# A change to a kernel

A Trainium2 kernel in raw Bass. Each change is traced through the code before it is run; then its result is given, and at the end why.

## The inputs

From the reference program:

~~~python
D_MODEL = 1024
BATCH = 1
SEQ = 256
DEPTH = 2
GRID_W = 64
CTX_LEN = 256
HEAD_DIM = 64
ROPE_BASE = 10000.0
NORM_EPS = 1e-6
NEG_INF = -1e30
Q_BLOCK = 128
DIFF_HEADS = 4
DIFF_WIDTH = DIFF_HEADS * 2 * HEAD_DIM
NA_HEADS = 8
NA_WIDTH = NA_HEADS * HEAD_DIM
NA_MAX_ROWS = 8
NA_COLS = 16
AB_Q_COLS = DIFF_WIDTH + NA_WIDTH
AB_IN = 3 * DIFF_WIDTH + 3 * NA_WIDTH
AB_OUT = DIFF_WIDTH + NA_WIDTH
GQA_HEADS = 16
GQA_KV_HEADS = 4
GQA_GROUP = GQA_HEADS // GQA_KV_HEADS
SWA_WINDOW = 128
C_Q_COLS = GQA_HEADS * HEAD_DIM
C_KV_COLS = GQA_KV_HEADS * HEAD_DIM
C_IN = C_Q_COLS + 2 * C_KV_COLS
FFN_HIDDEN = (8 * D_MODEL + 3 * 256 - 1) // (3 * 256) * 256
N_EVEN = (DEPTH + 1) // 2
N_ODD = DEPTH // 2
DEPTH_2 = 4
N_MIXERS = 3
MEM_LEN = 256
BLOCK = 128
ROPE_THETA = 10000.0
NEG = -1e30
LN_EPS = 1e-5
RMS_EPS = 1e-6
A_HEADS = 16
A_KV_HEADS = 4
A_HEAD_DIM = 64
A_WINDOW = 128
LRU_WIDTH = D_MODEL
LRU_BLOCKS = 4
LRU_BLOCK_W = LRU_WIDTH // LRU_BLOCKS
LRU_CONV = 4
LRU_C = 8.0
def setup_inputs(seed=0):
    out = dict(first_inputs(seed))
    for name, value in second_inputs(seed + 1).items():
        if name != "x":
            out[name + "_2"] = value
    return out
def setup_inputs(seed=0):
    import zlib
    import numpy as np
    out = dict(_drawn_inputs(seed))
    spreads = {}
    factors = {'norm_g': 8.0,
     'diff_lambda': 8.0,
     'diff_sub_g': 8.0,
     'na_rpb': 8.0,
     'attn_sinks': 8.0,
     'final_g': 5.481,
     'a_sinks_2': 7.629,
     'b_conv_b_2': 8.0,
     'b_b_rgate_2': 38.513,
     'b_b_igate_2': 8.0,
     'c_q_norm_2': 8.0,
     'c_kv_norm_2': 8.0,
     'f_conv_b_2': 8.0}
    for name, (base, spread) in spreads.items():
        noise = np.random.default_rng([zlib.crc32(name.encode()), seed]).standard_normal(out[name].shape)
        drawn = base * np.exp(spread * noise) if base else spread * noise
        out[name] = jnp.asarray(drawn.astype(out[name].dtype))
    for name, factor in factors.items():
        out[name] = (out[name] * factor).astype(out[name].dtype)
    return out
~~~

## The kernel

This version passes the check below. Parts that the changes do not touch are left out, as marked.

~~~python
import math
from contextlib import ExitStack
import numpy as np
import concourse.bass as bass
from concourse import mybir
P = 128
T = 256
D = 1024
KD = D // P
UNIT = 1024
UC = UNIT // KD
RING = 6
AHEAD = 4
EARLY = 19
# ... lines 15 to 22 stand in the diff
FAR = 1e30
HD = 64
# ... lines 25 to 37 left out
def head_columns(heads, within, base=0):
# ... lines 39 to 47 left out
    at, n = {}, 0
    for name, size in sizes:
        at[name] = n
# ... lines 51 to 55 left out
def constants():
# ... lines 57 to 60 left out
    half = np.concatenate([inv[:, None] * row, inv[:, None] * col])
# ... lines 62 to 92 left out
    at, n = {}, 0
    for name, size in stages:
        at[name] = n
        n += size
    return at, n
UNITS, N_UNITS = unit_bases()
COLS, N_COLS = column_layout()
class Ledger:
    def __init__(self):
        self.at = {}
# ... lines 103 to 109 left out
        self.at[event] = (name, self.count[name])
        return semaphore, 1
    def when(self, *event):
        if event not in self.at:
            if self.final:
                raise KeyError(event)
            return next(iter(self.semaphores.values())), 1
        name, value = self.at[event]
        return self.semaphores[name], value
def write_program(nc, ins, out, ledger):
# ... lines 120 to 123 left out
    AX = mybir.AxisListType
    mark, when = ledger.mark, ledger.when
    with ExitStack() as ctx:
# ... lines 127 to 134 stand in the diff
        nbias = sb("nbias", 8 * 384)
        scr = sb("scr", 5120)
        ring_at = nc.sbuf_base
        ring = sb("ring", RING * UNIT)
        ring_low = nc.alloc_sbuf_tensor_at("ring_low", [P, RING * UNIT], fp32r, offset=ring_at)
        ring_high = sb("ring_high", RING * UNIT, fp32r)
        hid_high = sb("hid_high", 2 * T, fp32r)
        hid_low = sb("hid_low", 2 * T, fp32r)
        cols = sb("cols", N_COLS)
# ... lines 144 to 150 left out
        small = sb("small", 96)
# ... lines 152 to 158 left out
        banks = [ctx.enter_context(nc.psum_tensor(f"bank{b}", [P, 512], fp32)) for b in range(8)]
        semaphores = {}
        def sem(name):
            semaphores[name] = ctx.enter_context(nc.semaphore(name))
            return semaphores[name]
        loaded = [sem(f"unit_loaded_{s}") for s in range(RING)]
        first_columns_loaded = sem("first_columns_loaded")
        ident_loaded = sem("ident_loaded")
        unit_high = sem("unit_high")
        unit_ready = sem("unit_ready")
        unit_used = sem("unit_used")
        columns_loaded = sem("columns_loaded")
        consts_loaded = sem("consts_loaded")
        x_loaded = [sem("first_x_loaded"), sem("second_x_loaded")]
        bias_loaded = sem("bias_loaded")
        mem_loaded = sem("mem_loaded")
        proj_ready = sem("proj_ready")
        stats_ready = sem("stats_ready")
        rot_ready = sem("rot_ready")
        scores_ready = sem("scores_ready")
        probs_t_ready = sem("probs_t_ready")
# ... lines 180 to 185 stand in the diff
        dve_step = sem("dve_step")
        conv_base = sem("conv_base")
        conv_step = sem("conv_step")
        tanh_ready = sem("tanh_ready")
        glu_half = sem("glu_half")
        hid_value = sem("hid_value")
        hid_rounded = sem("hid_rounded")
        hid_ready = sem("hid_ready")
        stored = sem("stored")
        ledger.begin(semaphores)
# ... lines 196 to 204 stand in the diff
            return qt[:, 2 * T * k:2 * T * (k + 1)]
        def K2(k):
# ... lines 207 to 215 left out
        def const(name, n, at=0):
# ... lines 217 to 226 left out
        def unit(u, at, n):
            a = UNIT * (u % RING) + at
            return ring_high[:, a:a + n], ring_low[:, a:a + n]
        def whole(buffer, u):
            return buffer[:, UNIT * (u % RING):UNIT * (u % RING + 1)]
# ... lines 232 to 236 left out
            return gains[:, at:at + 1]
        def mem_k(k):
# ... lines 239 to 255 stand in the diff
            return banks[4 + j][:, :]
        def bank_tile(m):
# ... lines 258 to 266 left out
        def sm(base, i, n=1):
# ... lines 268 to 270 left out
        def item(heads, nk, tiles, stream, dv, diff=None):
# ... lines 272 to 358 left out
        def four(base, s, n=4):
            at = base + 4 * (s % 4)
            return soft[:, at:at + n]
        def one(base, s, a, i):
            at = base + 4 * (s % 4) + 2 * i + a
# ... lines 364 to 372 stand in the diff
            return dict(tiles=[2 * (n % 2), 2 * (n % 2) + 1], stream=n // 2)
        def diff_out(h, s, i):
# ... lines 375 to 390 left out
        def ada_fill(plan, slot):
# ... lines 392 to 394 left out
            return plan["groups"][n], UNITS[plan["units"]] + 4 * n, stage
        FFNS = ["ffn_x0", "ffn_c0", "ffn_x1"] + [f"f{l}" for l in range(LAYERS2)]
        def ffn_base(name):
# ... lines 398 to 403 stand in the diff
                stream = ins["units"]
                def load(u):
                    if u >= RING:
                        sp.wait_ge(unit_used, u + 1 - RING)
                    sp.dma_start(whole(ring, u), stream[u]).then_inc(loaded[u % RING], 16)
                def load_columns(c0, c1, semaphore):
                    sp.dma_start(cols[:, c0:c1], ins["cols"][:, c0:c1]).then_inc(semaphore, 16)
                def load_consts(c0, c1, semaphore):
                    sp.dma_start(consts[:, c0:c1], ins["consts"][:, c0:c1]).then_inc(semaphore, 16)
                def load_x(half):
                    a = KD * T * half
                    sp.dma_start(xt[:, a:a + KD * T], ins["x"][:, a:a + KD * T]).then_inc(x_loaded[half], 16)
# ... lines 416 to 446 left out
            def _(pe):
                reader = {}
                state = {"owed": 0}
                def claim(b):
                    if b in reader:
                        pe.wait_ge(*when(*reader.pop(b)))
# ... lines 453 to 458 left out
                def product(out, w, x, start, stop, **more):
                    first = pe.matmul(out, w[0], x[0], start=start, stop=False, **more)
                    pe.matmul(out, w[0], x[1], start=False, stop=False, **more)
                    return first, pe.matmul(out, w[1], x[0], start=False, stop=stop, **more)
                def wait_high(u):
                    pe.wait_ge(unit_high, u + 1)
                def product_high(out, w, x, start):
                    first = pe.matmul(out, w[0], x[0], start=start, stop=False)
                    pe.matmul(out, w[0], x[1], start=False, stop=False)
                    return first
                def product_low(out, w, x, stop):
                    return pe.matmul(out, w[1], x[0], start=False, stop=stop)
                def project(st, u0, n_tiles, src, n, depth=KD, ready=None, base=0, per_unit=1, after=None, first=0,
                            bank=lambda m: m % 4):
                    width = P * per_unit
                    opened = first
                    if ready and per_unit == 1:
                        opened = min(3, n_tiles)
                        for k in range(depth):
                            pe.wait_ge(*when(*ready(k)))
                            for m in range(opened):
# ... lines 480 to 482 left out
                                one, mm = product(banks[m][:, 0:n], unit(u0 + m, k * width, P), src(k), k == 0,
# ... lines 484 to 650 left out
                def stats_summed(st, n=T, b=7, behind=KD - 1, total=None):
                    squares = banks[b][:, 2 * T - n:2 * T]
                    last = KD - 1
                    def after(m):
                        if m < behind:
                            return
                        claim(b)
                        pe.wait_ge(*when(st, "sqsum"))
                        pe.matmul(squares, ones[:, :], sums[:, 2 * T - n:2 * T] if total is None else total,
                                  start=True, stop=False,
                                  skip_group_check=True)
                        pe.wait_ge(*when(st, "sq", last))
                        pe.matmul(squares, ones[:, :], (sq if n == T else sq2)(last), start=False, stop=True,
                                  skip_group_check=True).then_inc(*mark(stats_ready, st, "stats"))
                        reader[6] = (st, "sqsum")
                        reader[b] = (st, "statsread")
                    return after
                def attention(st, items, needs, ada=None, behind=None, values_need=()):
# ... lines 669 to 741 left out
                        for o in range(len(d["tiles"])):
# ... lines 743 to 751 left out
                        for o, h in enumerate(d["tiles"]):
# ... lines 753 to 762 left out
                    for s in range(last + 1):
# ... lines 764 to 778 left out
                        values(s)
# ... lines 780 to 811 stand in the diff
                            one, mm = product(banks[mo // 2][:, T * (mo % 2):T * (mo % 2) + T], unit(u, P * mo, P),
                                              hid_split(t), first and mo % 2 == 0, last, skip_group_check=True)
                            if mo == 0:
                                one.then_inc(unit_used, 1)
# ... lines 816 to 846 stand in the diff
                def first_ada(g, part=range(4)):
# ... lines 848 to 875 left out
                          behind=lambda: values_ab(range(14, 16), bank=lambda n: n - 8), values_need=[("ab", "vout", 15)])
# ... lines 877 to 884 stand in the diff
                            rotate(k, 0, 2)
# ... lines 886 to 900 left out
                pe.wait_ge(*when("n10", "h", KD - 1))
# ... lines 902 to 909 left out
                attention("at1", gqa_items(512, band_masks, False, COLS["sinks_c"]), lambda s: c_needs if s == 0 else [],
                          ada=ADA1, behind=lambda: values_c(range(2, 4), bank=lambda n: n + 4),
# ... lines 912 to 918 stand in the diff
                for l in range(LAYERS2):
                    xin = lambda k: X(k, 0)
                    xready = (lambda k: ("last1", "x", k)) if l == 0 else (lambda k, l=l: (f"ln{l - 1}2", "x", k))
# ... lines 922 to 935 left out
                    elif kind == 1:
                        st = f"b{l}"
                        project(st + "u", UNITS[st + "_u"], 8, split(0), T, ready=xready)
                        for n in range(16):
# ... lines 940 to 945 left out
                            for k in range(2):
                                if g == 0:
                                    pe.wait_ge(*when(st, "usplit", 2 * (m // 2) + k))
                                one, mm = product(banks[b][:, 0:T],
# ... lines 950 to 958 left out
                    else:
# ... lines 960 to 964 left out
                        project(st + "uq", UNITS[st + "_uq"], 12, split(0), T, depth=3, per_unit=2,
                                ready=lambda k: (st + "cq", "h", k),
                                after=lambda m: rotate(st + "uq", m - 1) if m > 8 else None)
                        up = lambda k: split(0)(4 + k)
                        project(st + "uk", UNITS[st + "_ukv"], 8, up, T, depth=2, per_unit=4,
                                ready=lambda k: (st + "ckv", "h", k),
                                after=lambda m: rotate(st + "uq", 11) if m == 0 else None)
                        def behind(st=st):
                            for n in range(4):
# ... lines 974 to 976 left out
                                for k in range(2):
                                    one, mm = product(banks[4 + n][:, :], tokens(0)(4 + k, t), unit(u, 512 * k, 512),
# ... lines 979 to 994 left out
                    attention(f"x{l}t", mem_items(), needs,
                              behind=lambda l=l: project(f"x{l}q", UNITS[f"x{l}_q"], 8, split(0), T, first=6,
                                                         bank=lambda m: m))
# ... lines 998 to 1004 stand in the diff
                fed = [0]
                def feed(u, ahead=AHEAD):
                    while fed[0] < min(u + ahead, N_UNITS):
                        v = fed[0]
                        act.wait_ge(loaded[v % RING], 16 * (v // RING + 1))
                        act.activation(whole(ring_high, v), whole(ring, v), ACT.Copy).then_inc(unit_high, 1)
# ... lines 1011 to 1018 left out
                def context_half(st, tiles, dst, u0, scale=1.0):
                    for m in tiles:
                        feed(u0 + m)
                        act.wait_ge(*when(st, "proj", m))
                        act.activation(dst(m)[:, T:2 * T], banks[m % 4][:, T:2 * T], ACT.Copy, scale=scale
                                       ).then_inc(*mark(act_done, st, "half", m))
# ... lines 1025 to 1027 left out
                def high_of(st, event, src, s=0, tiles=KD, at=0):
                    for k in range(tiles):
                        act.wait_ge(*when(st, event, k))
# ... lines 1031 to 1037 stand in the diff
                    act.activation(ada_rows[0:4, :], banks[b][0:4, :], ACT.Copy).then_inc(*mark(act_done, "ada_rows", l, g))
                def ada_cols_out(l, g, b=7):
# ... lines 1040 to 1044 left out
                def squares(st, src, tiles=KD, u0=None):
                    for k in range(tiles):
# ... lines 1047 to 1049 left out
                        act.activation(sq(k), src(k), ACT.Square).then_inc(*mark(act_done, st, "sq", k))
# ... lines 1051 to 1090 left out
                def attention(st, items, ada=None, late=None, behind=None):
# ... lines 1092 to 1094 left out
                    turn = turn_plan(items, SUB_TURNS if st == "at0" else [])
# ... lines 1096 to 1111 left out
                    def out_pt(s, a):
                        d = items[s]
                        for n, (aa, blocks) in enumerate(fulls(d)):
                            if aa == a and on_scalar(d, n):
                                act.wait_ge(*when(st, "pt", s, n))
                                act.activation(probs_t(n, 0, P * len(blocks)), banks[turn[s, n]][:, 0:P * len(blocks)],
                                               ACT.Copy).then_inc(*mark(act_done, st, "ptout", s, n))
                    def out_high(s):
# ... lines 1120 to 1126 stand in the diff
                            act.wait_ge(*when("sub", "a", m, h))
                            for i in range(2):
                                a = act.activation(o_sb(s, T + P * i, P), diff_out(h, m, i), ACT.Square,
                                                   accum_out=sub_col(SS, h, m, i))
                            a.then_inc(*mark(act_done, "sub", "ss", m, h))
                    def sub_scale(n):
                        d = diff_pair(n)
                        act.wait_ge(*when("sub", "rstd"))
                        for h in d["tiles"]:
                            for i in range(2):
                                x = diff_out(h, d["stream"], i)
                                a = act.activation(x, x, ACT.Identity, scale=sub_col(SR, h, d["stream"], i))
# ... lines 1139 to 1145 stand in the diff
                            group, u, stage = ada_fill(ada, slot)
                            if stage < 3:
# ... lines 1148 to 1158 left out
                    for s in range(last + 1):
# ... lines 1160 to 1179 left out
                        if st == "at0" and s == SUB_ROOT:
                            act.wait_ge(*when("sub", "var"))
                            act.activation(soft[:, SR:SR + 16], soft[:, SS:SS + 16], ACT.Sqrt
                                           ).then_inc(*mark(act_done, "sub", "root"))
# ... lines 1184 to 1187 left out
                def ffn(name, aside=None):
                    base = ffn_base(name)
                    u0 = UNITS[name]
# ... lines 1191 to 1233 stand in the diff
                        if aside:
                            aside(n)
                    fed[0] = u0 + 3 * FT + AHEAD - 1
# ... lines 1237 to 1286 left out
                squares_both("f0", u0=UNITS["ab_out"])
                root("f0", 2 * T)
                shifted("f00", 0, 3, 0)
# ... lines 1290 to 1296 stand in the diff
                        shifted("n10", 1, 0, 0, range(4, KD))
                ffn("ffn_c0", aside=early_n10)
# ... lines 1299 to 1323 left out
                for l in range(LAYERS2):
# ... lines 1325 to 1330 left out
                    elif kind == 1:
# ... lines 1332 to 1345 left out
                        for n in range(16):
                            g, m = recurrent_gate(n)
                            dst = qt[:, T * m:T * (m + 1)] if g == 0 else kt[:, 2048 + T * m:2048 + T * (m + 1)]
# ... lines 1349 to 1419 left out
            def _(dve):
# ... lines 1421 to 1594 left out
                def attention(st, items, ada=None, behind=None):
# ... lines 1596 to 1598 left out
                    turn = turn_plan(items, SUB_TURNS if st == "at0" else [])
# ... lines 1600 to 1650 left out
                    def normalise(s):
# ... lines 1652 to 1656 left out
                        if d["diff"]:
# ... lines 1658 to 1665 left out
                            j.then_inc(*mark(dve_done, "sub", "a", m, h))
# ... lines 1667 to 1674 left out
                    def out_low(s):
# ... lines 1676 to 1689 stand in the diff
                        for a in range(2):
# ... lines 1691 to 1693 left out
                    for s in range(last + 1):
# ... lines 1695 to 1708 left out
                        if st == "at0" and s == SUB_ROOT - 1:
                            dve.wait_ge(*when("sub", "ss", 1, 3))
                            dve.tensor_scalar(soft[:, SS:SS + 16], soft[:, SS:SS + 16], 1.0 / P, EPS_RMS, ALU.mult, ALU.add
                                              ).then_inc(*mark(dve_done, "sub", "var"))
                        if st == "at0" and s == SUB_ROOT:
                            dve.wait_ge(*when("sub", "root"))
                            dve.reciprocal(soft[:, SR:SR + 16], soft[:, SR:SR + 16]
                                           ).then_inc(*mark(dve_done, "sub", "rstd"))
# ... lines 1717 to 1720 left out
                        modulations(*ada_fill(ada, 5 * last + 5)[0])
# ... lines 1722 to 1762 stand in the diff
                        if aside:
                            aside(n)
                def modulations(l, g):
# ... lines 1766 to 1769 left out
                    dst = mods[:, 96 * l + 8 * g:96 * l + 8 * (g + 1)].rearrange("p (m s) -> p m s", s=2)
# ... lines 1771 to 1774 left out
                def gains_of(l, which, k0=0, k1=KD):
                    dve.wait_ge(*when("mods", l, 1 + (k1 - 1) // 4 + 1 + 6 * which))
                    scale = mods[:, 96 * l + 16 * (1 + 3 * which):96 * l + 16 * (2 + 3 * which)]
# ... lines 1778 to 1889 left out
                def other_stream(n):
# ... lines 1891 to 1894 left out
                    scaled("f01", 0, 1, 1, 3, at=T, tiles=range(4 * n, 4 * n + 4))
                ffn("ffn_x0", aside=other_stream)
                gated_ffn("n10", "ffn_x0", 0, 0)
# ... lines 1898 to 1904 stand in the diff
                        scaled("n10", 1, 0, 0, 0, tiles=range(4, KD))
                ffn("ffn_c0", aside=early_n10)
# ... lines 1907 to 1950 left out
                for l in range(LAYERS2):
# ... lines 1952 to 1962 left out
                    elif kind == 1:
# ... lines 1964 to 1998 left out
                                              ).then_inc(*mark(dve_done, st, "value", j))
# ... lines 2000 to 2006 stand in the diff
                                dve.wait_ge(*when(st, "gateout", 8 + m))
# ... lines 2008 to 2090 left out
SUB_TURNS = [11, 12, 13, 14]
# ... lines 2092 to 2094 left out
def columns_units(w, cols=UC):
    return [tiles_of(w[:, c:c + cols]) for c in range(0, w.shape[1], cols)]
def ffn_units(gate, up, down):
# ... lines 2098 to 2106 stand in the diff
        out += [tiles_of(w[:w.shape[0] // 2, c:c + T]), tiles_of(w[w.shape[0] // 2:, c:c + T])]
    return out
def ada_units(w):
    return [tiles_of(w[T * e:T * (e + 1), c:c + 512]) for c in range(0, w.shape[1], 512) for e in range(4)]
def weight_units(x):
# ... lines 2112 to 2156 left out
    stream = np.zeros((N_UNITS, P, UNIT), np.float32)
    for name, at in UNITS.items():
        for i, part in enumerate(parts.get(name, [])):
# ... lines 2160 to 2187 left out
def kernel(**inputs):
# ... lines 2189 to 2201 left out
    for final in (False, True):
        ledger.final = final
        nc = bacc.Bacc("TRN2", target_bir_lowering=False, num_devices=1)
        ins = {n: nc.dram_tensor(f"in_{n}", a.shape, mybir.dt.float32, kind="ExternalInput").ap()
# ... lines 2206 to 2211 left out
~~~

## The check

Each version is built for the chip and then run in the instruction-level simulator with its race detector on. The run must end, and the outputs must be finite and agree with the reference within bounds. A version can fail by a data race, a semaphore race, a deadlock, NaN or inf, wrong values, a read of memory that it has not written, or a refusal by the build. The simulator fills memory that was never written with NaN and refuses most reads of bytes that still belong to an earlier tile. The race detector takes semaphore waits and drains, with what follows from them, as order. Queue order serves between TensorE's matmuls and transposes, except in the row-tile case below; on another engine it does not order a compute instruction's write after an earlier compute instruction's read, whatever the distance. It also counts as data races, when nothing orders them, two engines on one PSUM bank and 32-partition quadrant, reads included; two matmuls from different row tiles of one tiling mode into one bank and quadrant; and two Pool instructions in which different Q7 cores both read or both write the same 16 partitions, the cores being counted from each operand's start partition. A wait on an engine's compute instruction covers its earlier compute instructions. Most reads of SBUF or PSUM bytes last written under another tensor's name are refused, padding included.

## Change 1, to the kernel above

~~~diff
--- before.py
+++ after.py
@@ -15,8 +15,8 @@
 FF = 2816
 FT = FF // P
 BODY = 4
-LOOPS = (FT - 2) // BODY - 1
-PEELED = range(2 + BODY * LOOPS, FT)
+LOOPS = (FT - 3) // BODY
+PEELED = range(3 + BODY * LOOPS, FT)
 N_COND = P + 4 * (KD - 1)
 EPS_RMS = 1e-6
 EPS_LN = 1e-5
@@ -127,8 +127,7 @@
         def sb(name, cols, dt=fp32):
             return ctx.enter_context(nc.sbuf_tensor(name, [P, cols], dt))
         xt = sb("xt", 8 * 2 * T)
-        high = sb("high", 8 * 2 * T, fp32r)
-        low = sb("low", 8 * 2 * T, fp32r)
+        rounded = sb("rounded", 8 * 4 * T, fp32r)
         qt = sb("qt", 8 * 2 * T)
         kt = sb("kt", 8 * 2 * T)
         vt = sb("vt", 4 * D)
@@ -180,6 +179,7 @@
         attn_ready = sem("attn_ready")
         out_t_ready = sem("out_t_ready")
         gu_ready = sem("gu_ready")
+        whole_ready = sem("whole_ready")
         y_ready = sem("y_ready")
         act_done = sem("act_done")
         dve_done = sem("dve_done")
@@ -196,9 +196,11 @@
         def X(k, s, n=T):
             return xt[:, 2 * T * k + T * s:2 * T * k + T * s + n]
         def hi(k, s, n=T):
-            return high[:, 2 * T * k + T * s:2 * T * k + T * s + n]
+            return rounded[:, 4 * T * k + T * s:4 * T * k + T * s + n]
         def lo(k, s, n=T):
-            return low[:, 2 * T * k + T * s:2 * T * k + T * s + n]
+            return rounded[:, 4 * T * k + 2 * T + T * s:4 * T * k + 2 * T + T * s + n]
+        def hi_lo(k, s):
+            return rounded[:, 4 * T * k:4 * T * (k + 1)].rearrange("p (e c) -> p e c", e=2)[:, :, T * s:T * (s + 1)]
         def split(s, n=T):
             return lambda k: (hi(k, s, n), lo(k, s, n))
         def Q2(k):
@@ -239,17 +241,15 @@
             return X(k, 1)
         def mem_v(tile, c0, c1):
             return nbias[:, D * tile + c0:D * tile + c1]
-        def hid(n):
-            return banks[7][:, T:2 * T]
+        def hid(conv):
+            return banks[7][:, T:2 * T] if conv else banks[7][:, 0:T]
         def hid_split(n):
             a = T * (n % 2)
             return hid_high[:, a:a + T], hid_low[:, a:a + T]
         def tanh_buf(n, conv):
-            return banks[6][:, 0:T] if conv else qt[:, 1024 + T * (n % 2):1024 + T * (n % 2) + T]
-        def glu_buf(n, conv):
-            return banks[7][:, 0:T] if conv else qt[:, 1536 + T * (n % 2):1536 + T * (n % 2) + T]
-        def conv_buf(n, half):
-            return qt[:, 2048 + 512 * (n % 2) + T * half:2048 + 512 * (n % 2) + T * half + T]
+            return qt[:, 1024 + T * (n % 2):1024 + T * (n % 2) + T] if conv else banks[7][:, T:2 * T]
+        def glu_buf(n):
+            return qt[:, 1536 + T * (n % 2):1536 + T * (n % 2) + T]
         def pair(buffer, j, at=0):
             return buffer[:, at + 2 * T * j:at + 2 * T * (j + 1)]
         def pair_bank(j):
@@ -364,9 +364,10 @@
             return soft[:, at:at + 1]
         def turned(slot):
             return scr[:, 4096 + T * (slot % 4):4096 + T * (slot % 4) + T]
-        def tiles_in(buffer, d):
+        def tiles_in(part, d):
             t, n, s = d["tiles"][0], len(d["tiles"]), d["stream"]
-            return buffer[:, :].rearrange("p (k c) -> p k c", c=2 * T)[:, t:t + n, T * s:T * (s + 1)]
+            at = T * s + (2 * T if part == "low" else 0)
+            return rounded[:, :].rearrange("p (k c) -> p k c", c=4 * T)[:, t:t + n, at:at + T]
         def in_bank(b, n):
             return banks[b][:, 0:T * n].rearrange("p (k c) -> p k c", c=T)
         def diff_pair(n):
@@ -398,6 +399,16 @@
             return FT * FFNS.index(name)
         def conv_index(name):
             return FFNS.index(name) - 3
+        def down_unit(t):
+            return 6 + 3 * t if t < FT - 2 else 2 * FT + t
+        def whole_of(n, half, conv):
+            if half and not conv:
+                return banks[7][:, 0:T]
+            return qt[:, 2048 + 512 * (n % 2) + T * half:2048 + 512 * (n % 2) + T * half + T]
+        def conv_of(half):
+            return banks[6 + half][:, 0:T]
+        def gate_bank(n):
+            return 0 if n == 1 else 4
         with nc.Block() as block:
             @block.sync
             def _(sp):
@@ -780,32 +791,31 @@
                         fill(5 * s + 4)
                     out_t(last)
                     fill(5 * last + 5)
-                def ffn(name, src, ready, aside=None):
+                def ffn(name, stream, ready, aside=None):
                     u0, base = UNITS[name], ffn_base(name)
                     assert state["owed"] == 1
-                    claim(4)
-                    claim(5)
                     def gate_unit(t):
-                        return u0 + 3 * t - 1 - (1 if t == FT - 1 else 0)
-                    def down_unit(t):
-                        return u0 + (3 * t + 4 if t < FT - 3 else 3 * FT - (FT - t))
+                        return u0 + (2 * t if t < 3 else 3 * t - 2)
+                    def both_of(b):
+                        return banks[b][:, :].rearrange("p (e c) -> p e c", e=2)
+                    def taken(r, t, half):
+                        pe.wait_ge(whole_ready, r * (2 * BODY) + (2 * (base + t) + 1 + half))
                     def gate_up(r, t, halves=(0, 1)):
-                        if t >= 2:
-                            pe.wait_ge(hid_ready, r * BODY + (base + t - 1))
                         for half in halves:
-                            u = gate_unit(t) + half
-                            out = banks[4 + t % 2][:, T * half:T * (half + 1)]
+                            u, b = gate_unit(t) + half, gate_bank(t) + half
+                            if t >= 2:
+                                taken(r, t - 1 if t > 2 else 0, half)
                             pe.wait_ge(unit_high, r * (3 * BODY) + (u + 1))
                             for k in range(KD):
-                                one = product_high(out, unit(u, k * P, P), src(k), k == 0)
+                                one = pe.matmul(both_of(b), unit(u, k * P, P)[0], hi_lo(k, stream), start=(k == 0), stop=False)
                                 if k == 0:
                                     one.then_inc(unit_used, 1)
                             pe.wait_ge(unit_ready, r * (3 * BODY) + (u + 1))
                             for k in range(KD):
-                                mm = product_low(out, unit(u, k * P, P), src(k), k == KD - 1)
-                        mm.then_inc(gu_ready, 1)
+                                mm = product_low(banks[b][:, 0:T], unit(u, k * P, P), (hi(k, stream),), k == KD - 1)
+                            mm.then_inc(gu_ready, 1)
                     def down(r, t, first=False, last=False):
-                        u = down_unit(t)
+                        u = u0 + down_unit(t)
                         pe.wait_ge(unit_ready, r * (3 * BODY) + (u + 1))
                         pe.wait_ge(hid_ready, r * BODY + (base + t + 1))
                         for mo in range(KD):
@@ -816,31 +826,36 @@
                             if last and mo % 2 == 1:
                                 mm.then_inc(*mark(y_ready, name, "y", mo // 2))
                                 reader[mo // 2] = (name, "zpair", mo // 2)
+                    opened = (4, 5, 0)
+                    for b in opened:
+                        claim(b)
                     for k in range(KD):
                         pe.wait_ge(*when(*ready(k)))
-                        for m in range(3):
+                        for m, b in enumerate(opened):
                             if k == 0:
                                 wait_unit(u0 + m)
-                            one, mm = product(banks[4 + m // 2][:, T * (m % 2):T * (m % 2) + T], unit(u0 + m, k * P, P),
-                                              src(k), k == 0 and m != 1, k == KD - 1, skip_group_check=True)
+                            one = pe.matmul(both_of(b), unit(u0 + m, k * P, P)[0], hi_lo(k, stream), start=(k == 0), stop=False)
+                            mm = product_low(banks[b][:, 0:T], unit(u0 + m, k * P, P), (hi(k, stream),), k == KD - 1)
                             if (k == 0 and m == 0) or (k == KD - 1 and m):
                                 one.then_inc(unit_used, 1)
-                            if k == KD - 1 and m == 1:
+                            if k == KD - 1:
                                 mm.then_inc(gu_ready, 1)
+                    for b in (1, 2, 3):
+                        claim(b)
                     gate_up(0, 1, halves=[1])
-                    for b in range(4):
-                        claim(b)
+                    gate_up(0, 2)
+                    taken(0, 1, 1)
                     down(0, 0, first=True)
                     if aside:
                         aside(KD - 1)
                     with pe.Fori(0, LOOPS) as r:
-                        for t in range(2, 2 + BODY):
+                        for t in range(3, 3 + BODY):
                             gate_up(r, t)
-                            down(r, t - 1)
+                            down(r, t - 2)
                     for t in PEELED:
                         gate_up(0, t)
-                        if t < FT - 2:
-                            down(0, t - 1)
+                        if t < FT - 1:
+                            down(0, t - 2)
                     for t in range(FT - 3, FT):
                         down(0, t, last=(t == FT - 1))
                     state["owed"] = 1
@@ -877,8 +892,8 @@
                 project("ab_out", UNITS["ab_out"], 8, split(0, 2 * T), 2 * T,
                         ready=lambda k: ("sub", "done", 2 + k // 2) if k < 4 else ("at0", "o", 8 + k),
                         after=stats_summed("f0", n=2 * T))
-                ffn("ffn_x0", split(0), lambda k: ("f00", "h", k))
-                ffn("ffn_c0", split(1), lambda k: ("f01", "h", k), aside=stats_summed("n10", b=6))
+                ffn("ffn_x0", 0, lambda k: ("f00", "h", k))
+                ffn("ffn_c0", 1, lambda k: ("f01", "h", k), aside=stats_summed("n10", b=6))
                 def turn_behind(q, k):
                     def after(m):
                         if m == 0:
@@ -912,7 +927,7 @@
                           values_need=[("c_v", "vout", 3)])
                 project("c_out", UNITS["c_out"], 8, split(0), T, ready=lambda k: ("at1", "o", k),
                         after=stats_summed("f10"))
-                ffn("ffn_x1", split(0), lambda k: ("f10", "h", k))
+                ffn("ffn_x1", 0, lambda k: ("f10", "h", k))
                 project("mem", UNITS["mem"], 8, split(0), T, ready=lambda k: ("mem", "h", k))
                 stats("last1")
                 project_v("mem", UNITS["mem"] + 8, 4, tokens(0), 2)
@@ -998,7 +1013,7 @@
                     project(f"x{l}o", UNITS[f"x{l}_out"], 8, split(0), T,
                             ready=lambda k, l=l: (f"x{l}t", "o", k // 2),
                             after=stats_tokens(f"ln{l}1", xin))
-                    ffn(f"f{l}", split(0), lambda k, l=l: (f"ln{l}1", "x", k))
+                    ffn(f"f{l}", 0, lambda k, l=l: (f"ln{l}1", "x", k))
                     stats_ffn(f"ln{l}2", xin)
             @block.scalar
             def _(act):
@@ -1031,7 +1046,7 @@
                         act.activation(hi(at + k, s), src(k), ACT.Copy).then_inc(*mark(act_done, st, "high", k))
                 def pair_high(st, j):
                     act.wait_ge(*when(st, "value", j))
-                    act.activation(tiles_in(high, dict(tiles=[2 * j, 2 * j + 1], stream=1)), in_bank(4 + j, 2), ACT.Copy
+                    act.activation(tiles_in("high", dict(tiles=[2 * j, 2 * j + 1], stream=1)), in_bank(4 + j, 2), ACT.Copy
                                    ).then_inc(*mark(act_done, st, "yhigh", j))
                 def ada_rows_out(l, g, b=7):
                     act.wait_ge(*when("ada", l, g))
@@ -1120,7 +1135,7 @@
                         d = items[s]
                         if not d["diff"]:
                             act.wait_ge(*when(st, "ot", s))
-                            act.activation(tiles_in(high, d), in_bank(turn[s, "ot"], len(d["tiles"])), ACT.Copy
+                            act.activation(tiles_in("high", d), in_bank(turn[s, "ot"], len(d["tiles"])), ACT.Copy
                                            ).then_inc(*mark(act_done, st, "ohigh", s))
                         else:
                             h, m = d["diff"]
@@ -1139,7 +1154,7 @@
                         a.then_inc(*mark(act_done, "sub", "scaled", n))
                     def sub_high(n):
                         act.wait_ge(*when("sub", "ot", n))
-                        act.activation(tiles_in(high, diff_pair(n)), in_bank(turn["sub", n], 2), ACT.Identity,
+                        act.activation(tiles_in("high", diff_pair(n)), in_bank(turn["sub", n], 2), ACT.Identity,
                                        scale=small[:, 1:2]).then_inc(*mark(act_done, "sub", "high", n))
                     def ada_rest(slot):
                         if ada_fill(ada, slot):
@@ -1191,43 +1206,44 @@
                     assert fed[0] == u0 + AHEAD - 1
                     feed(u0, AHEAD + 1)
                     act.activation(var[:, 8:9], mean_of[:, 0:1], ACT.Tanh)
-                    def tile(r, n, fed_ahead=False):
-                        b = banks[4 + n % 2]
-                        def feed_tile(units):
-                            for e in units:
-                                u = u0 + 3 * n + e
-                                act.wait_ge(loaded[u % RING], r * (48 * BODY // RING) + 16 * (u // RING + 1))
-                                act.activation(whole(ring_high, u), whole(ring, u), ACT.Copy).then_inc(unit_high, 1)
-                        act.wait_ge(gu_ready, r * BODY + (base + n + 1))
+                    def tile(r, n):
+                        def feed_unit(e):
+                            u = u0 + e
+                            act.wait_ge(loaded[u % RING], r * (48 * BODY // RING) + 16 * (u // RING + 1))
+                            act.activation(whole(ring_high, u), whole(ring, u), ACT.Copy).then_inc(unit_high, 1)
+                        coming = [5, 6] if n == 0 else [7, 8] if n == 1 else [3 * n + 3, 3 * n + 4, 3 * n + 5]
                         if name[0:3] == "ffn":
-                            act.activation(tanh_buf(n, False), b[:, 0:T], ACT.Tanh, scale=0.5).then_inc(tanh_ready, 1)
-                            if not fed_ahead:
-                                feed_tile([4])
+                            act.wait_ge(whole_ready, r * (2 * BODY) + (2 * (base + n) + 1))
+                            act.activation(tanh_buf(n, False), whole_of(n, 0, False), ACT.Tanh, scale=0.5
+                                           ).then_inc(tanh_ready, 1)
+                            feed_unit(coming[0])
                         else:
                             l = conv_index(name)
-                            for half in range(2):
+                            def first_tap(half):
                                 w = COLS["f_conv_w"] + (3 * l + 2) * 2 * FT + FT * half + n
                                 bb = COLS["f_conv_b"] + l * 2 * FT + FT * half + n
-                                act.activation(conv_buf(n, half), b[:, T * half:T * (half + 1)], ACT.Identity,
+                                act.wait_ge(whole_ready, r * (2 * BODY) + (2 * (base + n) + 1 + half))
+                                act.activation(conv_of(half), whole_of(n, half, True), ACT.Identity,
                                                scale=cols[:, bass.ds(r * BODY + w, 1)],
                                                bias=cols[:, bass.ds(r * BODY + bb, 1)]).then_inc(conv_base, 1)
-                            if not fed_ahead:
-                                feed_tile([4])
-                            act.wait_ge(conv_step, r * (4 * BODY) + (4 * (FT * l + n) + 3))
-                            act.activation(tanh_buf(n, True), conv_buf(n, 0), ACT.Tanh, scale=0.5).then_inc(tanh_ready, 1)
-                        feed_tile([5])
-                        if n == FT - 1:
-                            act.wait_ge(unit_used, u0 + 3 * FT - 2)
+                            first_tap(0)
+                            feed_unit(coming[0])
+                            act.wait_ge(conv_step, r * (4 * BODY) + (4 * (FT * l + n) + 2))
+                            act.activation(tanh_buf(n, True), conv_of(0), ACT.Tanh, scale=0.5).then_inc(tanh_ready, 1)
+                            first_tap(1)
+                        feed_unit(coming[1])
+                        if n >= 2:
+                            act.wait_ge(unit_used, r * (3 * BODY) + (u0 + down_unit(n - 2) + 1))
                         act.wait_ge(hid_value, r * BODY + (base + n + 1))
-                        act.activation(hid_split(n)[0], hid(n), ACT.Copy).then_inc(hid_rounded, 1)
-                        if n < FT - 1:
-                            feed_tile([6])
-                    for n in range(2):
-                        tile(0, n, fed_ahead=n == 0)
+                        act.activation(hid_split(n)[0], hid(name[0:3] != "ffn"), ACT.Copy).then_inc(hid_rounded, 1)
+                        if n >= 2:
+                            feed_unit(coming[2])
+                    for n in range(3):
+                        tile(0, n)
                         if aside:
                             aside(n)
                     with act.Fori(0, LOOPS) as r:
-                        for n in range(2, 2 + BODY):
+                        for n in range(3, 3 + BODY):
                             tile(r, n)
                     for n in PEELED:
                         tile(0, n)
@@ -1290,7 +1306,7 @@
                 ffn("ffn_x0", aside=lambda n: shifted("f01", 0, 3, 1, range(4 * n, 4 * n + 4)) if n < 2 else None)
                 squares("n10", lambda k: X(k, 0))
                 def early_n10(n):
-                    if n == 1:
+                    if n == 2:
                         root("n10")
                         shifted("n10", 1, 0, 0, range(0, 4))
                     elif n == PEELED[0]:
@@ -1676,14 +1692,14 @@
                         d = items[s]
                         if not d["diff"]:
                             dve.wait_ge(*when(st, "ohigh", s))
-                            dve.tensor_tensor(tiles_in(low, d), in_bank(turn[s, "ot"], len(d["tiles"])),
-                                              tiles_in(high, d).bitcast(fp32), ALU.subtract
+                            dve.tensor_tensor(tiles_in("low", d), in_bank(turn[s, "ot"], len(d["tiles"])),
+                                              tiles_in("high", d).bitcast(fp32), ALU.subtract
                                               ).then_inc(*mark(dve_done, st, "o", s))
                     def sub_low(n):
                         d = diff_pair(n)
                         dve.wait_ge(*when("sub", "high", n))
-                        dve.scalar_tensor_tensor(out=tiles_in(low, d), in0=in_bank(turn["sub", n], 2),
-                                                 scalar=small[:, 1:2], in1=tiles_in(high, d).bitcast(fp32),
+                        dve.scalar_tensor_tensor(out=tiles_in("low", d), in0=in_bank(turn["sub", n], 2),
+                                                 scalar=small[:, 1:2], in1=tiles_in("high", d).bitcast(fp32),
                                                  op0=ALU.mult, op1=ALU.subtract
                                                  ).then_inc(*mark(dve_done, "sub", "done", n))
                     for s in range(ahead):
@@ -1722,41 +1738,55 @@
                 def ffn(name, aside=None):
                     base = ffn_base(name)
                     def tile(r, n):
-                        b = banks[4 + n % 2]
-                        if name[0:3] == "ffn":
-                            g, u = b[:, 0:T], b[:, T:2 * T]
-                        else:
-                            g, u = conv_buf(n, 0), conv_buf(n, 1)
+                        conv = name[0:3] != "ffn"
+                        wholes = [whole_of(n, half, conv) for half in range(2)]
+                        def add_halves(half):
+                            b = banks[gate_bank(n) + half]
+                            dve.wait_ge(gu_ready, r * (2 * BODY) + (2 * (base + n) + 1 + half))
+                            dve.tensor_reduce(wholes[half], b[:, :].rearrange("p (e c) -> p c e", e=2), AX.X, ALU.add
+                                              ).then_inc(whole_ready, 1)
+                        def taps(half):
                             l = conv_index(name)
                             cb = FT * l
-                            dve.wait_ge(conv_base, r * (2 * BODY) + (2 * (cb + n) + 2))
+                            dve.wait_ge(conv_base, r * (2 * BODY) + (2 * (cb + n) + 1 + half))
                             for tap in (1, 0):
-                                for half in range(2):
-                                    w = COLS["f_conv_w"] + (3 * l + tap) * 2 * FT + FT * half + n
-                                    lag = 2 - tap
-                                    if tap == 0:
-                                        dve.wait_ge(conv_step, r * (4 * BODY) + (4 * (cb + n) + 1 + half))
-                                    dst = conv_buf(n, half)
-                                    dve.scalar_tensor_tensor(out=dst[:, lag:T], in0=b[:, T * half:T * half + T - lag],
-                                                             scalar=cols[:, bass.ds(r * BODY + w, 1)], in1=dst[:, lag:T],
-                                                             op0=ALU.mult, op1=ALU.add).then_inc(conv_step, 1)
-                            dve.wait_ge(conv_step, r * (4 * BODY) + (4 * (cb + n) + 4))
-                        dve.wait_ge(tanh_ready, r * BODY + (base + n + 1))
-                        conv = name[0:3] != "ffn"
-                        dve.scalar_tensor_tensor(out=glu_buf(n, conv), in0=tanh_buf(n, conv), scalar=1.0, in1=g, op0=ALU.add,
-                                                 op1=ALU.mult).then_inc(glu_half, 1)
+                                w = COLS["f_conv_w"] + (3 * l + tap) * 2 * FT + FT * half + n
+                                lag = 2 - tap
+                                if tap == 0:
+                                    dve.wait_ge(conv_step, r * (4 * BODY) + (4 * (cb + n) + 2 * half + 1))
+                                dst = conv_of(half)
+                                dve.scalar_tensor_tensor(out=dst[:, lag:T], in0=wholes[half][:, 0:T - lag],
+                                                         scalar=cols[:, bass.ds(r * BODY + w, 1)], in1=dst[:, lag:T],
+                                                         op0=ALU.mult, op1=ALU.add).then_inc(conv_step, 1)
+                        def gate(g):
+                            dve.wait_ge(tanh_ready, r * BODY + (base + n + 1))
+                            dve.scalar_tensor_tensor(out=glu_buf(n), in0=tanh_buf(n, conv), scalar=1.0, in1=g,
+                                                     op0=ALU.add, op1=ALU.mult).then_inc(glu_half, 1)
+                        add_halves(0)
+                        if conv:
+                            taps(0)
+                            add_halves(1)
+                            gate(conv_of(0))
+                            taps(1)
+                            dve.wait_ge(conv_step, r * (4 * BODY) + (4 * (FT * conv_index(name) + n) + 4))
+                            u = conv_of(1)
+                        else:
+                            gate(wholes[0])
+                            add_halves(1)
+                            u = wholes[1]
+                            dve.wait_ge(whole_ready, r * (2 * BODY) + (2 * (base + n) + 2))
                         dve.wait_ge(glu_half, r * BODY + (base + n + 1))
-                        dve.scalar_tensor_tensor(out=hid(n), in0=glu_buf(n, conv), scalar=0.5, in1=u, op0=ALU.mult,
+                        dve.scalar_tensor_tensor(out=hid(conv), in0=glu_buf(n), scalar=0.5, in1=u, op0=ALU.mult,
                                                  op1=ALU.mult).then_inc(hid_value, 1)
                         h, l_ = hid_split(n)
                         dve.wait_ge(hid_rounded, r * BODY + (base + n + 1))
-                        dve.tensor_tensor(l_, hid(n), h.bitcast(fp32), ALU.subtract).then_inc(hid_ready, 1)
-                    for n in range(2):
+                        dve.tensor_tensor(l_, hid(conv), h.bitcast(fp32), ALU.subtract).then_inc(hid_ready, 1)
+                    for n in range(3):
                         tile(0, n)
                         if aside:
                             aside(n)
                     with dve.Fori(0, LOOPS) as r:
-                        for n in range(2, 2 + BODY):
+                        for n in range(3, 3 + BODY):
                             tile(r, n)
                     for n in PEELED:
                         tile(0, n)
@@ -1898,7 +1928,7 @@
                 for k in range(KD):
                     gather("n10", k)
                 def early_n10(n):
-                    if n == 1:
+                    if n == 2:
                         norm("n10", D, EPS_RMS, b=6)
                         scaled("n10", 1, 0, 0, 0, tiles=range(0, 4))
                     elif n == PEELED[0]:
@@ -2000,7 +2030,7 @@
                         def pair_low(j):
                             d = dict(tiles=[2 * j, 2 * j + 1], stream=1)
                             dve.wait_ge(*when(st, "yhigh", j))
-                            dve.tensor_tensor(tiles_in(low, d), in_bank(4 + j, 2), tiles_in(high, d).bitcast(fp32),
+                            dve.tensor_tensor(tiles_in("low", d), in_bank(4 + j, 2), tiles_in("high", d).bitcast(fp32),
                                               ALU.subtract).then_inc(*mark(dve_done, st, "y", j))
                         for j in range(4):
                             for m in (2 * j, 2 * j + 1):
@@ -2098,9 +2128,9 @@
     g, u = columns_units(gate), columns_units(up)
     d = [down[P * t:P * (t + 1)] for t in range(FT)]
     out = [g[0], u[0]]
-    for t in range(1, FT - 1):
-        out += [g[t], u[t], d[t - 1]]
-    return out[:-1] + [g[FT - 1], u[FT - 1]] + d[FT - 3:]
+    for t in range(1, FT):
+        out += [g[t], u[t]] + ([d[t - 2]] if 1 < t < FT - 1 else [])
+    return out + d[FT - 3:]
 def value_units(w):
     out = []
     for c in range(0, w.shape[1], T):
~~~

### Trace

1. Hunks in order.
- `LOOPS = (FT - 3) // BODY`, with `PEELED` from `3 + BODY * LOOPS`.
- `high` and `low` merge into `rounded`; `hi`, `lo`, `hi_lo` and `tiles_in` index it.
- New semaphore `whole_ready`.
- `hid`, `tanh_buf`, `glu_buf`, `whole_of` and `conv_of` are placed in `qt` and banks 6 and 7. `down_unit` moves out of PE's `ffn` with a new formula, and `gate_bank` is new.
- PE `ffn`: 512-column high products, tile 1 in banks 0 and 1, `down` two tiles behind, two `gu_ready` per tile.
- ACT `ffn`: new feed order, tanh and first taps read `whole_of`. The `early_n10` hook moves to n = 2.
- DVE `ffn`: `add_halves`, `taps`, `gate`.
- `ffn_units` reorders the stream. The other hunks adapt calls.

2. Loop constants. FT = 22. The old `LOOPS` is 20//4 - 1 = 4 and the new one 19//4 = 4. `PEELED` becomes 19..21. Trips cover tiles 3..18. Left-out loaders that might use `LOOPS` see the same 4, and 12 units per trip still divides by RING 6.

3. Stream order. `ffn_units` yields g0 u0 g1 u1, g2 u2 d0, ..., g20 u20 d18, g21 u21, d19 d20 d21: 66 units. `gate_unit` gives 0, 2, 4, 7, ..., 58, 61. `down_unit` gives 6 for tile 0, 60 for 18, and 63, 64, 65 for 19..21. PE consumes 0, 1, 2 (interleaved), 3, 4, 5, 6, then 7, 8, 9, and so on; the peel takes 55, 56, 57, 58, 59, 60, 61, 62, 63, 64, 65. Both agree.

4. `rounded` layout. It has 8*1024 columns, equal to the two old buffers together. `hi(k,s)` starts at 1024k + 256s and `lo` 512 later. `hi_lo` views e = 2 with step 512 and slices 256s, so it names exactly those bytes. `split(0, 2 * T)` still finds 512 contiguous columns. `tiles_in` adds 512 for low. Widths match.

5. PE arithmetic. `both_of(b)` receives w_high*x_high and w_high*x_low over 512 columns, one bank; the low product adds w_low*x_high to columns 0..255. Summing the halves gives the former three products. `start` at k = 0 clears the whole bank's bits. Do the interleaved opening groups clear each other? They use banks 4, 5 and 0, so no. `stop` covers only columns 0..255: the Trainium skill's PSUM page says last_mm has no observable effect and describes the zero region as the whole bank. How the group check treats this is not printed, so it remains a small uncertainty.

6. Bank reuse on PE. Tile 2 rewrites 4 and 5 after `taken(0, 0, half)`, that is `whole_ready` at least 2*base+1 and 2*base+2, raised by the reductions that read those banks. Tile 3 waits for tile 2; at r = 1 the value grows by 8, which is tile 6. Tile 1 occupies 0 and 1; does `down(0, 0, first=True)` overwrite it too soon? `taken(0, 1, 1)` waits for both reductions. Claims of 4, 5, 0 precede opening; 1, 2, 3 follow before their first write.

7. `gu_ready` order: g0, u0, g1 from the opening, then u1, then two per tile. DVE waits 2*(base+n)+1+half, with 8 per trip. Exact.

8. Feed and ring. Before tile 0 units 0..4 are fed. Tile 0 feeds 5, 6; tile 1 feeds 7, 8; tile 2 feeds 9, 10, 11; tile 21 feeds 66, 67, 68, matching `fed[0] = u0 + 3 * FT + AHEAD - 1` = u0+69. `load(u)` needs `unit_used` at least u-5. With one increment owed, the count reaches u0+v at unit v's first matmul (in the opening, at k = 7 for v = 1, 2), when unit v-1 is finished. Unit 3n+3 needs count 3n-2, gate n's first matmul, already done; 3n+4 needs 3n-1, its second half, which needs only reductions of tile n-1; 3n+5 needs 3n, the first matmul of `down(n-2)`. No wait turns back on itself.

9. Can the new `unit_used` wait on ACT deadlock? For n = 2 it asks u0+7: unit 7's first matmul, gate 3. That needs `whole_ready` of tile 2 half 0 and unit 7, fed in tile 1. For n = 20 it asks u0+61, gate 21, fed in tile 19. For n = 21 it asks u0+64, the first matmul of `down(20)`, which needs `hid_ready` of tile 20 and unit 64, fed in tile 20. All precede it. It also protects `hid_split(n)` from `down(n-2)`, and DVE inherits that through `hid_rounded`.

10. Plain path, bank 7. Columns 256..511 hold tanh, columns 0..255 hold the up half and then hid. Could ACT write tanh of n+1 while DVE subtracts tile n? ACT waits `whole_ready` from `add_halves(0)` of n+1, issued on DVE after that subtract, so the wait covers it. DVE's own rewrite of columns 0..255 follows `tanh_ready`, which carries the same order back, so the read-before-write question on DVE closes. ACT returns to the bank only after `hid_value`, and DVE subtracts after `hid_rounded`.

11. Plain path, data. The gate half is written to `qt` by DVE, then read by ACT after `whole_ready` and by DVE after `tanh_ready`, which follows it. The up half gets the explicit wait for 2*(base+n)+2. The in-place hid uses identical addresses. Each DVE operation has at most one PSUM tensor input, and PSUM outputs are fp32.

12. Convolution path. ACT writes bank 6 after `whole_ready`; DVE taps wait `conv_base` 2n+1, then `conv_step` 4n+1; ACT tanh waits 4n+2. DVE reads bank 6 in `gate` only after `tanh_ready`. ACT's `first_tap(1)` writes bank 7 while DVE may reduce bank 5 or read bank 6, different banks. DVE reaches bank 7 after `conv_base` 2n+2, then waits 4n+3 and 4n+4. Increments are in the order half 0 tap 1, tap 0, half 1 tap 1, tap 0, matching `2 * half + 1`. The next tile's ACT write of bank 6 waits on a later DVE reduction, which covers `gate`.

13. Reuse of `qt`. `whole_of` alternates 2048..2559 and 2560..3071, within 4096 columns. Tile n+2 overwrites after `glu_half`, `conv_step` and `hid_rounded` waits that cover the readers, DVE's own included. The plain path newly occupies 2048..3071; the places of `sq` and `sums` are left out, so a clash there cannot be tested.

14. The `early_n10` move. PE's `aside(KD - 1)` now follows gate 2 and `down(0,0)`. With the old n = 1 hook, DVE would wait for statistics before tile 2; PE needs only tiles 0 and 1 for `down`, and the new n = 2 hook is later still. Gate 3, which ACT tile 2 needs, does not depend on the norm. Bank 6 is free in the plain path, and stream 0 writes do not meet stream 1 reads.

15. Leaving. The last `down` waits `hid_ready` 21, which covers ACT and DVE in banks 6 and 7; `hid_ready` and `hid_value` keep one count per tile.

16. No fault follows from the printed lines. The riskiest new access is the shared use of bank 7 columns 0..255 for up half and hid; it closes at ACT's `whole_ready` wait before tanh and DVE's `tanh_ready` wait. The remaining doubt is the group check and the hidden `qt` users. The forecast is a pass.

Verdict before the run: it passes the check (chance of passing: 76 in 100).

### Result

The version passed the check. It also gave the right result on a Trainium2 chip.

## Why change 1 passed

A near version failed with a data race:

~~~text
PsumBankConflict: PSUM bank conflict (core 0): PE WRITE(bank6) and the earlier DVE WRITE(bank6) both use PSUM bank 6, partitions 0-31, and nothing orders them: the earlier instruction is DVE instruction #565 and engine PE is only synchronized with DVE instructions through #561.
Prior Instruction I-20066 : DVE TensorReduce wait:S[gu_ready]>=49 out=[dt.float32@bank6_set:[[512, 128], [1, 256]]] in=[dt.float32@bank4_set:[[512, 128], [1, 256], [256, 2]]] op=AluOpType.add axis=AxisListType.X  update:S[whole_ready]++1
[cut]
~~~

From that version to this one (the hunks that bear on the fault; 8 others are left out):

~~~diff
--- before.py
+++ after.py
@@ -404,6 +402,10 @@
         def down_unit(t):
             return 6 + 3 * t if t < FT - 2 else 2 * FT + t
-        def whole_of(half, conv):
-            return banks[6][:, T * half:T * (half + 1)] if conv or half == 0 else banks[7][:, 0:T]
+        def whole_of(n, half, conv):
+            if half and not conv:
+                return banks[7][:, 0:T]
+            return qt[:, 2048 + 512 * (n % 2) + T * half:2048 + 512 * (n % 2) + T * half + T]
+        def conv_of(half):
+            return banks[6 + half][:, 0:T]
         def gate_bank(n):
             return 0 if n == 1 else 4
@@ -1213,5 +1215,5 @@
                         if name[0:3] == "ffn":
                             act.wait_ge(whole_ready, r * (2 * BODY) + (2 * (base + n) + 1))
-                            act.activation(tanh_buf(n, False), whole_of(0, False), ACT.Tanh, scale=0.5
+                            act.activation(tanh_buf(n, False), whole_of(n, 0, False), ACT.Tanh, scale=0.5
                                            ).then_inc(tanh_ready, 1)
                             feed_unit(coming[0])
@@ -1738,5 +1740,5 @@
                     def tile(r, n):
                         conv = name[0:3] != "ffn"
-                        wholes = [whole_of(half, conv) for half in range(2)]
+                        wholes = [whole_of(n, half, conv) for half in range(2)]
                         def add_halves(half):
                             b = banks[gate_bank(n) + half]
~~~

The easiest place to break is bank 6 in `ffn_c0`. There PE runs `aside=stats_summed("n10", b=6)` after `down(0, 0, first=True)`, and by then it has waited only for the reductions of tiles 0 and 1.

In the near version `whole_of(0, False)` was `banks[6][:, 0:T]`. The DVE reduction in the message waits for `gu_ready` at 49 = 2*(22+2)+1, which is tile 2, half 0 of `ffn_c0`. It wrote bank 6 while nothing ordered it before a PE write there. That write is likely the statistics matmul, which the message does not name. Its columns 256..511 miss the reduction's 0..255, but the rule goes by bank and 32-partition quadrant, as both the message and the Trainium skill's PSUM page say.

This version's `whole_of(n, half, conv)` puts the plain gate half in `qt` columns 2048 and up, and the up half in bank 7. No plain tile touches bank 6, so `squares` there meets no tile's access. Among the FFN tiles' buffers, only `conv_of(0)` lies in bank 6, in FFN calls that pass PE no `aside`. In the plain path bank 7's own sharing is ordered by `whole_ready`, `tanh_ready`, `hid_value` and `hid_rounded`.

The trace in hindsight. Step 14 carried the decisive fact, "Bank 6 is free in the plain path", but did not set the PE statistics write against tile 2's reduction. Step 16 ranked bank 7 as the riskiest place instead; the near version failed on bank 6.

Step 8: "which needs only reductions of tile n-1" is false. `gate_up` also waits for `unit_high` and `unit_ready`, and for tile 2 it takes tile 0 (`t - 1 if t > 2 else 0`). The feed order still closes.

Step 12: DVE cannot "reduce bank 5" for the same tile while `first_tap(1)` writes bank 7, because that call waits for `whole_ready` at the count which the second half's reduction raises. The order is stronger than the step says.

Step 13: "The plain path newly occupies 2048..3071" is too wide. The plain up half is in bank 7, so the plain path uses only 2048..2303 and 2560..2815 of that range.

Steps 5 and 13 left doubts, about the group check and hidden users of `qt`. The pass settles both for the checker, and the right result on the chip agrees. Step 13 rested on left-out lines.

To carry over. When a change moves a per-tile intermediate into a PSUM bank, check every callback that runs between the tiles on another engine for the same bank and quadrant, even at disjoint columns, and find the wait that covers the newest tile.
